# A change to a kernel

A Trainium2 kernel in raw Bass. Each change is traced through the code before it is run; then its result is given, and at the end why.

## The inputs

From the reference program:

~~~python
D_MODEL = 1024
BATCH = 1
SEQ = 256
DEPTH = 2
PLE_DIM = 256
EPS = 1e-6
CHUNK = 64
ROPE_THETA = 10000.0
RET_HEADS = 4
RET_DK = 128
RET_DV = 256
RET_QK = RET_HEADS * RET_DK
RET_V = RET_HEADS * RET_DV
GDN_HEADS = 8
GDN_DK = 128
GDN_DV = 128
GDN_QK = GDN_HEADS * GDN_DK
GDN_V = GDN_HEADS * GDN_DV
GDN_CONV_DIM = 2 * GDN_QK + GDN_V
CONV_WIDTH = 4
D_FF = 2816
N_EXPERTS = 8
TOP_K = 2
D_FF_EXPERT = 1408
N_DENSE = (DEPTH + 1) // 2
N_MOE = DEPTH // 2
OFF_RQ = RET_QK
OFF_RK = OFF_RQ + RET_QK
OFF_RV = OFF_RK + RET_V
OFF_RG = OFF_RV + RET_V
OFF_GQKV = OFF_RG + GDN_CONV_DIM
OFF_GZ = OFF_GQKV + GDN_V
OFF_GA = OFF_GZ + GDN_HEADS
OFF_GB = OFF_GA + GDN_HEADS
OFF_MG_RET = OFF_GB + D_MODEL
D_IN = OFF_MG_RET + D_MODEL
SPLIT_IDX = (OFF_RQ, OFF_RK, OFF_RV, OFF_RG, OFF_GQKV, OFF_GZ, OFF_GA, OFF_GB, OFF_MG_RET)
N_MIXERS = 2
N_A_LAYERS = (DEPTH + 1) // 2
N_B_LAYERS = DEPTH // 2
HG_EXPAND = 128
HG_HEADS = D_MODEL // HG_EXPAND
HG_KDIM = HG_EXPAND
HG_CHUNK = 32
def setup_inputs(seed=0):
    out = dict(first_inputs(seed))
    for name, value in second_inputs(seed + 1).items():
        if name != "x":
            out[name + "_2"] = value
    return out
def setup_inputs(seed=0):
    import zlib
    import numpy as np
    out = dict(_drawn_inputs(seed))
    spreads = {}
    factors = {'norm_ple': 8.0}
    for name, (base, spread) in spreads.items():
        noise = np.random.default_rng([zlib.crc32(name.encode()), seed]).standard_normal(out[name].shape)
        drawn = base * np.exp(spread * noise) if base else spread * noise
        out[name] = jnp.asarray(drawn.astype(out[name].dtype))
    for name, factor in factors.items():
        out[name] = (out[name] * factor).astype(out[name].dtype)
    return out
~~~

## The kernel

This version passes the check below. Parts that the changes do not touch are left out, as marked.

~~~python
from contextlib import ExitStack
import numpy as np
import concourse.bass as bass
from concourse import mybir
F32 = mybir.dt.float32
U32 = mybir.dt.uint32
I32 = mybir.dt.int32
ALU = mybir.AluOpType
ACT = mybir.ActivationFunctionType
AX = mybir.AxisListType.X
P = 128
T = 256
TT = T // P
# ... lines 14 to 19 left out
HALF = 4
# ... lines 21 to 23 left out
GROUPS = (4, 4, 3)
# ... lines 25 to 57 left out
    half = 64
# ... lines 59 to 77 left out
def host_layout(x):
# ... lines 79 to 84 left out
    for l in range(DEPTH):
# ... lines 86 to 91 left out
        b[f"alog{l}"] = np.broadcast_to(x["a_log"][l][None, :], (P, GH))
        b[f"dtb{l}"] = np.broadcast_to(x["dt_bias"][l][None, :], (P, GH))
# ... lines 94 to 101 left out
def build(nc, columns, ins, out, unit_freed):
    ctx = ExitStack()
    with ctx:
        def sb(name, shape, dt=F32):
            return ctx.enter_context(nc.sbuf_tensor(name, shape, dt))
        sems = []
        def sem(name):
            sems.append(ctx.enter_context(nc.semaphore(name)))
            return sems[-1]
        NCOL, NFIRST = ins["small"].shape[1], columns["first"][0]
# ... lines 112 to 120 left out
        def col(name, a=0, b=None):
            o, w = columns[name]
            return small[:, o + a:o + (w if b is None else b)]
        def area(k0, n, **shape):
            v = work[:, int(k0 * 1024):int(k0 * 1024) + n]
            return v
        ident, ones = col("ident"), col("mI", P, T)
        triu = col("mI", 0, P)
        triu_ones = col("mI", 0, T)
        eps, mhalf, mean = col("eps"), col("mhalf"), col("mean")
        used = [0]
        def small_tile(n):
            used[0] += n
            assert used[0] <= 660
            return tiny[:, used[0] - n:used[0]]
        ssum, msq, rstd, rstd2 = small_tile(2), small_tile(2), small_tile(2), small_tile(2)
        gsq = small_tile(2 * KT).rearrange("p (k j) -> p k j", j=2)
        hsum, hms, hrs = small_tile(16), small_tile(16), small_tile(16)
        bst, bag, brs = small_tile(12), small_tile(4), small_tile(2)
        gcol, beta = small_tile(16), small_tile(16)
        gx, gab, gab2 = small_tile(16), small_tile(16), small_tile(16)
        gcn, nea = small_tile(16), small_tile(8)
        gates, lg8, sel8 = (small_tile(16) for _ in range(3))
        nm1, e8, es = small_tile(2), small_tile(16), small_tile(2)
        mod = small_tile(48)
        gmix, gmix2, grow, grow2 = small_tile(8), small_tile(8), small_tile(8), small_tile(8)
        lbe, lbr, lbs, oml = small_tile(8), small_tile(8), small_tile(8), small_tile(8)
        small_in, rest_in, x_in, pos_in = sem("small_in"), sem("rest_in"), sem("x_in"), sem("pos_in")
        crow_in = sem("crow_in")
        slab_in = [sem(f"slab_in{i}") for i in range(R)]
        slab_used = sem("slab_used")
        psum_full = sem("psum_full")
        act_step, dve_step, pool_step = sem("act_step"), sem("dve_step"), sem("pool_step")
        h_new, u_raw, plg_raw, rb_out = sem("h_new"), sem("u_raw"), sem("plg_raw"), sem("rb_out")
        sq_done, sq_sum, ms_done, rstd_done = sem("sq_done"), sem("sq_sum"), sem("ms_done"), sem("rstd_done")
        diag_done, y_part = sem("diag_done"), sem("y_part")
        u_ready, u_mul, u_shift = sem("u_ready"), sem("u_mul"), sem("u_shift")
        nat_ready, t_by_dve, t_by_act = sem("nat_ready"), sem("t_by_dve"), sem("t_by_act")
        rope_in, rope_cos, rope_out = sem("rope_in"), sem("rope_cos"), sem("rope_out")
        rope_tab = sem("rope_tab")
        ret_v, ret_g, ret_s, ret_var, ret_rs = (sem(n) for n in ("ret_v", "ret_g", "ret_s", "ret_var", "ret_rs"))
        conv_in, conv_acc, conv_out, gz_out = sem("conv_in"), sem("conv_acc"), sem("conv_out"), sem("gz_out")
        ab_x, ab_abs, ab_soft, ab_bc, g_ready = sem("ab_x"), sem("ab_abs"), sem("ab_soft"), sem("ab_bc"), sem("g_ready")
        sq_out, nrm_root, qk_norm = sem("sq_out"), sem("nrm_root"), sem("qk_norm")
        v_beta, dec_arg, dec_exp, dec_mask, kb_out, a_out = (
            sem(n) for n in ("v_beta", "dec_arg", "dec_exp", "dec_mask", "kb_out", "a_out"))
# ... lines 167 to 172 stand in the diff
            sem(n) for n in ("rows_out", "pick_act", "pick_dve", "put_act", "put_dve", "rows_act", "rows_dve", "put_done"))
        pk_pick, pk_silu, pk_mul, pk_turn = sem("pk_pick"), sem("pk_silu"), sem("pk_mul"), sem("pk_turn")
        pk_half, slab_late = sem("pk_half"), [sem(f"slab_late{i}") for i in range(R)]
        cond_out, mod_out, y_out = sem("cond_out"), sem("mod_out"), sem("y_out")
        ada_in, ada_sum = [sem(f"ada_in{i}") for i in range(4)], sem("ada_sum")
        hg_q, hg_f, hg_lb, hg_ff, hg_ln, hg_b, hg_exp, hg_mul, hg_nat, hg_a, hg_s, hg_lo = (
            sem(n) for n in ("hg_q", "hg_f", "hg_lb", "hg_ff", "hg_ln", "hg_b", "hg_exp", "hg_mul", "hg_nat", "hg_a", "hg_s", "hg_lo"))
        at_v, at_s, at_p, at_t, at_o, at_lse, at_lo, at_part = (
            sem(n) for n in ("at_v", "at_s", "at_p", "at_t", "at_o", "at_lse", "at_lo", "at_part"))
        y_zero, gate_row, ple_out, plg_out, hg_v, hg_gt, tab_sin = (
            sem(n) for n in ("y_zero", "gate_row", "ple_out", "plg_out", "hg_v", "hg_gt", "tab_sin"))
        up_phase, snap_out, quad_out, w_sum, t_sum = (
            sem(n) for n in ("up_phase", "snap_out", "quad_out", "w_sum", "t_sum"))
        gsq_done, rms_ln, rms_done = sem("gsq_done"), sem("rms_ln"), sem("rms_done")
        down_phase, d_tok, d_sum, y_copy, y_mix, y_new = (
            sem(n) for n in ("down_phase", "d_tok", "d_sum", "y_copy", "y_mix", "y_new"))
        q_phase, q_snap, q_sum, q_out, tq_ready = (
            sem(n) for n in ("q_phase", "q_snap", "q_sum", "q_out", "tq_ready"))
        out_done = sem("out_done")
        block = ctx.enter_context(nc.Block())
        T_ORDER = []
        S_ORDER = []
        for l in range(DEPTH):
            T_ORDER += [f"oret{l}", f"ogdn{l}"]
            S_ORDER += [f"mix{l}", f"ffn{l}", f"ple{l}"]
        S_ORDER += ["final"]
        for l in range(DEPTH):
            T_ORDER += [f"so{l}"]
            S_ORDER += [f"smix{l}", f"spost{l}", f"sffn{l}", f"spostf{l}"]
        COLUMN_ORDER = ["ffn1", "final", "smix0"]
        RMS_ORDER = [n for n in S_ORDER if n not in COLUMN_ORDER]
        RAW_ORDER = ["mix0", "ple0", "mix1", "ffn1", "ple1"]
        U_ORDER = ["mix0", "ffn0", "ple0", "mix1", "ffn1", "ple1"]
        H_ORDER = ["mix0", "ffn0", "ple0", "mix1", "ffn1", "ple1", "final", "smix0", "sffn0", "smix1", "sffn1"]
        def turned(name):
            return T_ORDER.index(name) + 1
        slabs = []
        def slab_list():
            def wide(name, w, k0, n, c0, c):
                slabs.append((name, w[k0:k0 + n * P, c0:c0 + c].rearrange("(k p) c -> p k c", p=P), n, c))
            def linear(name, w, c0, width, kt=KT):
                for j in range(width // 512):
                    for half in range(kt // 4):
                        wide(name, w, half * 512, 4, c0 + j * 512, 512)
            def quad(name, w, c0):
                for j, half in ((1, 1), (0, 0), (1, 0), (0, 1)):
# ... lines 219 to 332 left out
        def tick(s_, by=1):
            ticks[id(s_)] = ticks.get(id(s_), 0) + by
            last[0] = (s_, ticks[id(s_)])
            if s_ is psum_full:
                full_at[current[0]] = last[0]
            return s_
# ... lines 339 to 350 left out
        def full(eng, name):
            eng.wait_ge(*full_at[name])
            return ps[slot_of[name]]
        def free(name):
            freed_now[name] = (name_of[id(last[0][0])], last[0][1])
# ... lines 356 to 359 left out
        def dstep(dve, i_):
            steps["dve"] += 1
            i_.then_inc(tick(dve_step), 1)
            dve.wait_ge(dve_step, steps["dve"])
# ... lines 364 to 377 left out
        def linear_t(pe, slab, unit, src=uT, first=None, early=False, between=None, ready=None):
            acc = take_unit(pe, unit)
            for half in range(2):
# ... lines 381 to 383 left out
                for m in range(4):
                    mm = linear_t_tile(pe, acc, w, half, m, src, first if m == 0 else None)
# ... lines 386 to 392 left out
        def linear_t_tile(pe, acc, w, half, m, src, first=None):
            for k in range(4):
                if first is not None:
                    u_wait(pe, first, half * 4 + k)
                mm = pe.matmul(acc[:, m * T:(m + 1) * T], w[:, k, m * P:(m + 1) * P],
                               src[:, half * 4 + k, :], start=(half == 0 and k == 0 and m % 2 == 0),
                               stop=(half == 1 and k == 3), skip_group_check=True)
            return mm
        def linear_n(pe, slab, unit, src=uT, halves=2):
            acc = take_unit(pe, unit)
            for half in range(halves):
                w = take_slab(pe, slab)
                for t in range(TT):
                    for k in range(4):
                        mm = pe.matmul(acc[:, t * 512:(t + 1) * 512], src[:, half * 4 + k, t * P:(t + 1) * P],
# ... lines 408 to 418 left out
        def token_blocks(src):
            return [[src[:, 4 * a:4 * a + 4, t * P:(t + 1) * P] for t in range(TT)] for a in range(2)]
# ... lines 421 to 423 left out
        def quad_phases_pe(pe, slab, natural, src=uT, sums=tq, sums_ready=None, first=None, s1=None, before_last=None,
# ... lines 425 to 436 left out
            (B11, B12), (B21, B22) = token_blocks(src)
# ... lines 438 to 536 left out
        def quad_add_dve(dve, slab, which, snaps, dst):
# ... lines 538 to 544 left out
            elif dst.shape[1] == KT:
# ... lines 546 to 571 left out
        def token_quad_dve(dve, name, src=uT, sums=tq):
            (B11, B12), (B21, B22) = token_blocks(src)
# ... lines 574 to 605 left out
        def sq_act(act, name, i, src):
            a, b = PARTS[i]
            act.activation(flat8(squares(name))[:, a * T:b * T], src, ACT.Square).then_inc(tick(sq_done), 1)
        def sq_block_act(act, name, i, src):
            act.activation(block_of(squares(name), i), block_of(src, i), ACT.Square).then_inc(tick(sq_done), 1)
# ... lines 611 to 677 left out
        def root_of_act(act, name):
# ... lines 679 to 681 left out
            act.activation(rbs, rbs, ACT.Exp, scale=-0.5).then_inc(tick(rms_done), 1)
# ... lines 683 to 697 left out
        def turn_pe(pe, name, src):
            pe.wait_ge(nat_ready, T_ORDER.index(name) + 1)
            for half in range(2):
                acc = take_unit(pe, f"t{half}{name}")
                for k in range(4):
                    for t in range(TT):
                        a = (half * 4 + k) * P
                        mm = pe.transpose(acc[:, k * T + t * P:k * T + (t + 1) * P], src[:, t, a:a + P], ident)
                mm.then_inc(tick(psum_full), 1)
        def turn_half_pe(pe, name, src, half):
            acc = take_unit(pe, f"t{half}{name}")
            for k in range(4):
                for t in range(TT):
                    a = (half * 4 + k) * P
                    mm = pe.transpose(acc[:, k * T + t * P:k * T + (t + 1) * P], src[:, t, a:a + P], ident)
            mm.then_inc(tick(psum_full), 1)
        def halves_pe(pe, name, src, lo_ready, lo_n, slab, unit, dst, early=False):
            pe.wait_ge(lo_ready, lo_n)
            turn_half_pe(pe, name, src, 0)
# ... lines 717 to 729 left out
            pe.wait_ge(nat_ready, turned(name))
            turn_half_pe(pe, name, src, 1)
# ... lines 732 to 736 left out
        def turn_lo_act(act, name, dst, gain):
            acc = full(act, f"t0{name}")
            for k in range(4):
                i_ = act.activation(dst[:, k, :], acc[:, k * T:(k + 1) * T], ACT.Identity, scale=gain[:, k:k + 1])
# ... lines 741 to 759 left out
        def turn_act(act, name, dst, gain, shift=None, same=False):
            unit = f"t1{name}"
            acc = full(act, unit)
            for k in range(4):
                g = gain[:, 0:1] if same else gain[:, 4 + k:5 + k]
                b = 0.0 if shift is None else shift[:, 4 + k:5 + k]
                i_ = act.activation(dst[:, 4 + k, :], acc[:, k * T:(k + 1) * T], ACT.Identity, bias=b, scale=g)
# ... lines 767 to 826 left out
        def rope_pool(pool, n, dst, cos, ready=None):
            pool.wait_ge(*((rope_in, n + 1) if ready is None else ready))
            pool.tensor_tensor(dst.rearrange("p (a t) -> p a t", a=4), rope_x[n % 2].rearrange("p (a t) -> p a t", a=4),
                               cos.unsqueeze(1).broadcast_to([P, 4, T]), ALU.mult).then_inc(tick(rope_cos), 1)
        def rope_dve(dve, n, dst, sin, half, scale=None, ready=None):
# ... lines 832 to 834 left out
            for a in (0, half):
                b = half - a
                i_ = dve.tensor_tensor(rope_tmp[a:a + half].rearrange("p (a t) -> p a t", a=4),
                                       rope_x[n % 2][b:b + half].rearrange("p (a t) -> p a t", a=4),
                                       sin[b:b + half].unsqueeze(1).broadcast_to([half, 4, T]), ALU.mult)
# ... lines 840 to 842 left out
            if scale is not None:
                dstep(dve, i_)
                d4 = dst.rearrange("p (a t) -> p a t", a=4)
                i_ = dve.tensor_tensor(d4, d4, scale.unsqueeze(1).broadcast_to([P, 4, T]), ALU.mult)
# ... lines 847 to 851 left out
        o_gdn = area(6, 2048).rearrange("p (t d) -> p t d", t=TT)
# ... lines 853 to 873 left out
        hsqr = area(19, 1024)
# ... lines 875 to 923 left out
        def mixer_tail_pe(pe, l):
# ... lines 925 to 966 left out
            halves_pe(pe, f"ogdn{l}", o_gdn, gdn_lo, l + 1, f"brgdn{l}", f"brgdn{l}", oT)
# ... lines 968 to 972 left out
        def beside_pe(pe, l, i):
# ... lines 974 to 976 left out
            src = oT if name == "brret" else uT
# ... lines 978 to 984 left out
            mm = linear_t_tile(pe, ps[slot_of[unit]], beside_slab[0], part, m, src)
# ... lines 986 to 988 left out
        def solve_pe(pe, l, half):
            def spread(n):
                i = l * GH + n
                pe.wait_ge(ab_bc, i + 1)
                acc = take_unit(pe, f"sp{l}{n}")
                b = bc[n % 2]
                pe.matmul(acc[:, 0:T], b[:, 0, :], triu_ones, start=True, stop=False)
                pe.matmul(acc[:, P:T], b[:, 1, :], triu, start=False, stop=True)
                pe.matmul(acc[:, 512:640], b[:, 2, :], ident, start=True, stop=True)
                pe.matmul(acc[:, 640:768], b[:, 3, :], ident, start=True, stop=True).then_inc(tick(psum_full), 1)
# ... lines 999 to 1009 left out
            h0 = half * HALF
            spread(h0)
            for n in range(h0, h0 + HALF):
                if n + 1 < h0 + HALF:
                    spread(n + 1)
                gram(n)
                for i in range(2):
                    beside_pe(pe, l, 24 * half + 2 * (n - h0) + i)
# ... lines 1018 to 1046 left out
            for i in range(HALF):
                mm = pe.matmul(acc[:, i * P:(i + 1) * P], XT[:, i, :], vb[:, 0, (h0 + i) * P:(h0 + i + 1) * P],
# ... lines 1049 to 1052 left out
            for i in range(HALF):
# ... lines 1054 to 1057 left out
            for i in range(HALF):
                mm = pe.matmul(acc[:, i * P:(i + 1) * P], XT[:, HALF + i, :], vb[:, 1, (h0 + i) * P:(h0 + i + 1) * P],
# ... lines 1060 to 1063 left out
            for i in range(HALF):
# ... lines 1065 to 1070 left out
        def mixer_act(act, l):
# ... lines 1072 to 1096 left out
            conv_tap_act(act, l, 2, gk)
            conv_tap_act(act, l, 3, gk)
            quad_snaps(act, gv, conv_snaps, ("P4", "P1"))
            root_act(act, l, 1)
            conv_silu(act, l, 2)
            square_act(act, l, 2)
            quad_snaps(act, gv, conv_snaps, ("P5", "P6"))
            root_act(act, l, 2)
            conv_silu(act, l, 3)
            square_act(act, l, 3)
            conv_tap_act(act, l, 4, gv)
            conv_tap_act(act, l, 5, gv)
            quad_snaps(act, gz, conv_snaps, ("P4",))
            act.activation(nea, col(f"alog{l}"), ACT.Exp).then_inc(tick(ab_abs), 1)
            quad_snaps(act, gz, conv_snaps, ("P1",))
            conv_silu(act, l, 4)
            act.wait_ge(ab_x, l + 1)
            astep(act, act.activation(gab, gx, ACT.Abs))
            astep(act, act.activation(gab2, gab, ACT.Exp, scale=-1.0))
            act.activation(gab, gab2, ACT.Ln, bias=1.0).then_inc(tick(ab_soft), 1)
            acc = full(act, f"ab{l}")
            act.activation(gbeta[:, :, 2:4], acc[:, 0:32].rearrange("p (t c) -> p c t", t=TT)[:, 8:16, :], ACT.Sigmoid).then_inc(tick(ab_soft), 1)
            quad_snaps(act, gz, conv_snaps, ("P5", "P6"))
            root_act(act, l, 3)
            conv_silu(act, l, 5)
            quad_done(act, gz)
            act.activation(o_gdn, o_gdn, ACT.Silu).then_inc(tick(gz_out), 1)
            turn_act(act, f"oret{l}", oT, col(f"ret_gn{l}"))
            for half in range(2):
                s = 2 * l + half
                for n in range(half * HALF, half * HALF + HALF):
                    i = l * GH + n
                    act.wait_ge(dec_arg, i + 1)
                    act.activation(dec[n % 2], dec[n % 2], ACT.Exp).then_inc(tick(dec_exp), 1)
                if half == 0:
                    merge_gate_act(act, l, "ret", 0)
                for lev in range(1, 7):
                    unit = f"m{lev}{l}{half}"
                    i_ = act.activation(MS.rearrange("p n c -> p (n c)"), full(act, unit)[:, :], ACT.Copy)
                    i_.then_inc(tick(m_out), 1)
                    free(unit)
                    if half == 1 and lev == 2:
                        merge_gate_act(act, l, "gdn", 0)
                merge_gate_act(act, l, ("ret", "gdn")[half], 1)
                for j, u in enumerate((U1, U2)):
                    unit = f"u{j + 1}{l}{half}"
                    i_ = act.activation(u, full(act, unit)[:, 0:512], ACT.Copy)
                    i_.then_inc(tick(u_out), 1)
                    free(unit)
                act.activation(hsqr, full(act, f"o{l}{half}")[:, :], ACT.Square).then_inc(tick(hn_sq), 1)
            turn_lo_act(act, f"ogdn{l}", oT, col(f"gdn_gn{l}").broadcast_to([P, KT]))
        def merge_gate_act(act, l, br, j):
            unit = f"mg{br}{l}{j}"
            acc = full(act, unit)
            if br == "ret" and j == 1:
                act.wait_ge(merged_out, 4 * l + 1)
            act.activation(sg[2 * (br == "gdn") + j], acc[:, :], ACT.Sigmoid).then_inc(tick(sig_out), 1)
            free(unit)
        def last_tap_act(act, l, j, src):
            w = col(f"conv{l}")
            for a in range(4):
                i_ = act.activation(cacc[j % 2][:, a, :], src[:, a, :], ACT.Copy,
                                    scale=w[:, (4 * j + a) * 4 + 3:(4 * j + a) * 4 + 4])
            return i_
        def conv_tap_act(act, l, j, slab):
            n = 6 * l + j
            if j >= 2:
                act.wait_ge(conv_acc, n - 1)
                act.wait_ge(conv_out, n - 1)
            act.wait_ge(q_out, 4 * quad_no[slab] + 2 * (j % 2) + 2)
            last_tap_act(act, l, j, cin[j % 2][:, :, 3:259]).then_inc(tick(conv_in, 2), 2)
        def conv_silu(act, l, j):
            act.wait_ge(conv_acc, 6 * l + j + 1)
            act.activation(cv[:, 4 * j:4 * j + 4, :], cacc[j % 2], ACT.Silu).then_inc(tick(conv_out), 1)
        def square_act(act, l, j):
            act.wait_ge(conv_out, 6 * l + j + 1)
            if j >= 2:
                act.wait_ge(*full_at[f"nrm{l}{j - 2}"])
            act.activation(sq[j % 2], cv[:, 4 * j:4 * j + 4, :].rearrange("p a t -> p (a t)"), ACT.Square).then_inc(tick(sq_out), 1)
        def root_act(act, l, j):
            unit = f"nrm{l}{j}"
            acc = full(act, unit)
            if 4 * l + j >= 1:
                act.wait_ge(qk_norm, 4 * l + j)
            i_ = act.activation(root, acc[:, :], ACT.Ln, bias=eps)
            astep(act, i_)
            free(unit)
            act.activation(root, root, ACT.Exp, scale=-0.5).then_inc(tick(nrm_root), 1)
        def mixer_dve(dve, l):
            if l == 0:
                raw_dve(dve, "mix0", 0, KT)
                for i in range(3):
                    sq_dve(dve, "mix0", i)
            spread_dve(dve, f"mix{l}")
            for half in range(2):
                dve.wait_ge(slab_used, raw_used[f"mix{l}"] - 1 + half)
                rescale_dve(dve, 4 * half, 4 * half + 4)
            if l == 0:
                dve.wait_ge(rest_in, 16)
# ... lines 1196 to 1204 left out
            dve.nop().then_inc(tick(ret_v), 1)
# ... lines 1206 to 1208 left out
            def retention(what):
# ... lines 1210 to 1237 left out
                if n == RET_H - 1:
                    dve.nop().then_inc(tick(nat_ready), 1)
# ... lines 1240 to 1264 left out
            def add(slab, *which):
                for w in which:
                    if slab in (gk, gv) and w[1] == "1":
                        dve.wait_ge(conv_acc, 6 * l + 2 * (slab == gv) + int(w[0]))
                    quad_add_dve(dve, slab, w, snap_buffers(24 if slab == gq else 0), o_gdn if slab == gz else conv_dst)
# ... lines 1270 to 1298 left out
            dve.tensor_tensor(g2(gx), ga, col(f"dtb{l}").unsqueeze(1).broadcast_to([P, TT, GH]), ALU.add).then_inc(tick(ab_x), 1)
# ... lines 1300 to 1308 left out
            i_ = dve.scalar_tensor_tensor(gbeta[:, :, 0:2].rearrange("p c t -> p t c"), g2(gx), -1.0,
                                     nea.unsqueeze(1).broadcast_to([P, TT, GH]), ALU.mult, ALU.mult)
# ... lines 1311 to 1317 left out
            for t in range(TT):
                unit = f"v{l}{t}"
                acc = full(dve, unit)
                i_ = dve.tensor_tensor(vb[:, t, :].rearrange("p (n c) -> p n c", c=P), acc[:, :].rearrange("p (n c) -> p n c", c=P),
                                       gbeta[:, :, 2 + t].unsqueeze(2).broadcast_to([P, GH, P]), ALU.mult)
# ... lines 1323 to 1331 left out
            turn_hi_dve(dve, f"ogdn{l}", oT, col(f"gdn_gn{l}").broadcast_to([P, KT]))
# ... lines 1333 to 1338 left out
            add_h(dve, [f"wo{l}{j}" for j in range(2)], f"ffn{l}")
        def merge_dve(dve, l, br, j):
            unit = f"br{br}{l}{j}"
            i = 4 * l + 2 * (br == "gdn") + j
            acc = full(dve, unit)
            dve.wait_ge(sig_out, i + 1)
            if i:
                dve.wait_ge(merged_out, i)
            m = merged[:, 4 * j:4 * j + 4, :].rearrange("p k t -> p (k t)")
            gate = sg[2 * (br == "gdn") + j]
            if br == "ret":
                dve.tensor_tensor(m, acc[:, :], gate, ALU.mult).then_inc(tick(merged_out), 1)
                free(unit)
            else:
                dstep(dve, dve.tensor_tensor(btmp, acc[:, :], gate, ALU.mult))
                free(unit)
                dve.tensor_tensor(m, m, btmp, ALU.add).then_inc(tick(merged_out), 1)
        def add_h(dve, units, following):
            for i, (a, b) in enumerate(PARTS):
                unit = units[a // 4]
                if i == 1:
                    dve.wait_ge(*bank_at[unit])
                    acc = ps[slot_of[unit]]
                else:
                    acc = full(dve, unit)
                hh = flat8(h)[:, a * T:b * T]
                dve.tensor_tensor(hh, hh, acc[:, (a % 4) * T:(a % 4 + b - a) * T], ALU.add).then_inc(tick(h_new), 1)
                if i in (0, 3):
                    free(unit)
                if i == 0 and following in RAW_ORDER:
                    raw_dve(dve, following, 0, 4)
                if i < 2:
                    sq_dve(dve, following, i)
            if following == "ffn1":
                raw_dve(dve, following, 4, KT)
            sq_dve(dve, following, 2)
            if following in RAW_ORDER and following != "ffn1":
                raw_dve(dve, following, 4, KT)
        def solve_dve(dve, l, half):
            s = 2 * l + half
            h0 = half * HALF
            def decay(n):
                unit = f"sp{l}{n}"
                acc = full(dve, unit)
                d = dec[n % 2]
                dve.tensor_scalar(d[:, 0:T], acc[:, 0:T], gcn[:, n:n + 1], 0.0, ALU.subtract, ALU.min)
# ... lines 1385 to 1394 stand in the diff
                dve.tensor_tensor(AT[:, n - h0, :], acc[:, 0:384], decS[n % 2], ALU.mult).then_inc(tick(a_out), 1)
                dve.tensor_tensor(QK[:, n - h0, :], acc[:, 512:896], decI[n % 2], ALU.mult).then_inc(tick(a_out), 1)
                free(unit)
            if half == 1:
                merge_dve(dve, l, "ret", 1)
            dve.wait_ge(c_out, 7 * s + 1)
            idb = ident.unsqueeze(1).broadcast_to([P, 8, P])
            dve.tensor_tensor(XT, idb, CT, ALU.subtract).then_inc(tick(x_out), 1)
            unit = f"x0{l}{half}"
            i_ = dve.tensor_copy(X.rearrange("p n c -> p (n c)"), full(dve, unit)[:, :])
            i_.then_inc(tick(x_out), 1)
            free(unit)
            xf, xtf = X.rearrange("p n c -> p (n c)"), XT.rearrange("p n c -> p (n c)")
            for lev in range(1, 7):
                if lev < 6:
                    unit = f"p{lev}{l}{half}"
                    acc = full(dve, unit)
                    i_ = dve.tensor_tensor(xf, xf, acc[:, :], ALU.subtract)
                    i_.then_inc(tick(x_out), 1)
                    free(unit)
                unit = f"q{lev}{l}{half}"
                acc = full(dve, unit)
                i_ = dve.tensor_tensor(xtf, xtf, acc[:, :], ALU.subtract)
                i_.then_inc(tick(x_out), 1)
                free(unit)
                if half == 0 and lev == 2:
                    merge_dve(dve, l, "ret", 0)
            unit = f"r{l}{half}"
            acc = full(dve, unit)
            v = vb[:, 1, half * 512:(half + 1) * 512]
# ... lines 1425 to 1447 stand in the diff
        def heads_pool(pool, n, k0, k1):
            pool.wait_ge(hn_ms, n + 1)
            pool.tensor_tensor(hrs[:, k0:k1], hms[:, k0:k1], mhalf[:, k0:k1], ALU.pow).then_inc(tick(hn_rs), 1)
        def mixer_pool(pool, l):
            if l == 0:
                pool.wait_ge(rest_in, 16)
            for j in range(2):
                rope_pool(pool, 2 * l + j, qk_ret[:, j * 1024:(j + 1) * 1024], col("cos1"))
            for n in range(RET_H):
                pool.wait_ge(ret_var, 4 * l + n + 1)
                pool.tensor_tensor(brs, brs, mhalf[:, 0:2], ALU.pow).then_inc(tick(ret_rs), 1)
            pool.wait_ge(g_ready, l + 1)
            def spread(n):
                if l * GH + n >= 2:
# ... lines 1462 to 1479 stand in the diff
                        pool.wait_ge(x_out, 13 * s + 1)
                    if lev >= 2:
                        pool.wait_ge(m_out, 6 * s + lev - 1)
                    m = col(f"mg{lev}").unsqueeze(1).broadcast_to([P, HALF, P])
                    pool.tensor_tensor(CT[:, 0:HALF, :], AT[:, :, 0:P], m, ALU.mult)
# ... lines 1485 to 1491 stand in the diff
        gbc = area(4, TT * 3 * P).rearrange("p (t r c) -> p t r c", t=TT, c=P)
        FFNS = [("ffn0", DENSE_E), ("ffn1", N_WIDE + len(SOLO)), ("sffn0", DENSE_E), ("sffn1", DENSE_E)]
        w_sums = [area(17 + 2 * k, 2048) for k in range(4)]
        def quad_area(name):
            if name == "ffn1":
                return area(12, 1024), area(13, 512), area(4, 512), area(13.5, 512), area(15.25, 512)
            return area(6, 1024), area(5.5, 512), area(7, 512), area(7.5, 512), area(8, 512)
        hid_all = area(0, DENSE_T * T).rearrange("p (a t) -> p a t", t=T)
        def hid_of(name, e, g):
            if name == "ffn1":
                return hid[g][:, 0:GROUPS[g], :]
            t0 = e * FE + sum(GROUPS[:g])
            return hid_all[:, t0:t0 + GROUPS[g], :]
        def token_sums(name):
            x = area(10, 2048) if name == "ffn1" else xn.rearrange("p t d -> p (t d)")
            return [x[:, 512 * i:512 * (i + 1)].rearrange("p (k t) -> p k t", t=P) for i in range(4)]
        QUAD0 = {"ffn0": 0, "ffn1": 6, "sffn0": 6 + 3 * N_WIDE, "sffn1": 12 + 3 * N_WIDE}
        WIDE = {name_: N_WIDE if name_ == "ffn1" else e_ for name_, e_ in FFNS}
        C_PHASES, SNAPS, QUADS = 7, 4, 3
        def quad_slabs(name, e, g):
            m0 = ffn_at[name][0] + (unit_slab(("up", e, g)) if name == "ffn1" else 4 * (3 * e + g))
            return {q: m0 + i for i, q in enumerate(("g0", "u0", "u1", "g1"))}
        def quad_order(name, e, g):
            first = ("P1", "P2", "P4") if name != "ffn1" and e + g == 0 else ("P1", "P4", "P2")
            return first + ("P6", "P5", "P7", "P3")
        def late_wait(pe, m):
            n0 = ffn_at["ffn1"][0]
            pe.wait_ge(slab_late[m % R], 16 * sum(n0 + j <= m and (n0 + j) % R == m % R for j in halved_slabs()))
        def slab_view(m, w):
            return ring[:, m % R, 0:4 * w].rearrange("p (k c) -> p k c", c=w)
        def quad_up_pe(pe, name, e, g):
            G, n, w = QUAD0[name] + 3 * e + g, GROUPS[g], GROUPS[g] * P
            at = quad_slabs(name, e, g)
            gate_bank, up_bank = ffn_at[name][1][0:2]
            a, b, c, d = gate_bank[:, 0:512], gate_bank[:, 512:1024], up_bank[:, 0:512], up_bank[:, 512:1024]
            lo = [uT[:, 0:4, t * P:(t + 1) * P] for t in range(TT)]
            hi = [uT[:, 4:8, t * P:(t + 1) * P] for t in range(TT)]
            T1, T2, T3, T4 = token_sums(name)
            S1, S2, S3, S4 = (s_[:, 0:4 * w].rearrange("p (k c) -> p k c", c=w) for s_ in w_sums)
            first = e + g == 0
            def product(acc, weights, x, start, u0=None, freed_slabs=0):
                for m in range(n):
                    for k in range(4):
                        if u0 is not None and m == 0:
                            u_wait(pe, name, u0 + k)
# ... lines 1537 to 1619 left out
        def quad_up_dve(dve, name, e, g, before_last=None, after_last=None):
# ... lines 1621 to 1644 left out
            if name == "ffn1":
                dstep(dve, dve.tensor_tensor(sil[:, 0:n * T], sil[:, 0:n * T], both_t[:, 0:n * T], ALU.mult))
                i_ = dve.tensor_tensor(hid[g][:, 0:n, :], sil[:, 0:n * T].rearrange("p (a t) -> p a t", t=T),
                                       gateb[:, e:e + 1, :].broadcast_to([P, n, T]), ALU.mult)
# ... lines 1649 to 1821 left out
        def ffn_dve(dve, name, gain, shift=None):
# ... lines 1823 to 1826 left out
            if name in ADA_IN:
                dve.wait_ge(cond_out, ADA_IN[name] + 1)
                dve.nop().then_inc(tick(ada_sum, ADA_B), ADA_B)
# ... lines 1830 to 2173 left out
        def moe_act(act):
# ... lines 2175 to 2182 left out
            for t in range(TT):
                act.activation(u_rows[:, t, :], full(act, f"rows{t}")[:, :], ACT.Identity,
                               scale=rstd[:, t:t + 1]).then_inc(tick(rows_out), 1)
# ... lines 2186 to 2223 left out
        def moe_dve(dve):
# ... lines 2225 to 2234 left out
            other, own = l2.unsqueeze(2).broadcast_to(full4), l2.unsqueeze(3).broadcast_to(full4)
            dve.tensor_tensor(four(gt4), other, own, ALU.is_gt)
            dstep(dve, dve.tensor_tensor(four(eq4), other, own, ALU.is_equal))
            low = col("low").rearrange("p (r e) -> p r e", e=EXPERTS).unsqueeze(1).broadcast_to(full4)
# ... lines 2239 to 2255 left out
            dstep(dve, dve.tensor_tensor(cmp8, key.unsqueeze(1).broadcast_to(full3), key.unsqueeze(2).broadcast_to(full3), ALU.is_gt))
            dstep(dve, dve.tensor_reduce(rank8, cmp8, AX, ALU.add))
            dstep(dve, dve.tensor_tensor(oh8, rank8.unsqueeze(1).broadcast_to(full3),
                                         col("order", 0, 8).unsqueeze(2).broadcast_to(full3), ALU.is_equal))
            dstep(dve, dve.tensor_tensor(ix8, oh8, col("order", 0, 8).unsqueeze(1).broadcast_to(full3), ALU.mult))
            dstep(dve, dve.tensor_reduce(ixs, ix8, AX, ALU.add))
            dve.tensor_copy(by_rank, ixs).then_inc(tick(rt_idx), 1)
            oh4 = oh8.unsqueeze(1).broadcast_to(full4)
            per_e = lambda x: x.rearrange("p (t e) -> p t e", t=TT).unsqueeze(2).broadcast_to(full4)
# ... lines 2265 to 2330 left out
        def moe_pool(pool):
            stat_pool(pool, "ffn1")
            pool.wait_ge(rt_l, 1)
            pool.tensor_copy(gbc, pg[:, :, 0:N_WIDE].unsqueeze(3).broadcast_to([P, TT, N_WIDE, P])).then_inc(tick(gate_b), 1)
# ... lines 2335 to 2393 left out
        def ple_dve(dve, l):
# ... lines 2395 to 2402 left out
            dve.tensor_tensor(plg[:, 0:4, :], acc[:, :].rearrange("p (k t) -> p k t", t=T),
                              rbs.unsqueeze(1).broadcast_to([P, 4, T]), ALU.mult).then_inc(tick(plg_raw), 1)
# ... lines 2405 to 2477 left out
        def postf_act(act, name, vec):
            n = 4 * int(name[-1])
            ready_root_act(act)
            def scaled(i):
                for k in range(*PARTS[i]):
                    i_ = act.activation(yg_ffn[:, k, :], y_of[:, k, :], ACT.Identity, scale=vec[:, k:k + 1])
# ... lines 2484 to 2492 left out
        def post_act(act, name, units, vec):
# ... lines 2494 to 2503 left out
            def scaled(i):
                acc = ps[slot_of[units[PARTS[i][0] // 4]]]
                for k in range(*PARTS[i]):
                    i_ = act.activation(yg_mix[:, k, :], acc[:, k % 4 * T:(k % 4 + 1) * T], ACT.Identity, scale=vec[:, k:k + 1])
# ... lines 2508 to 2519 left out
        def post_dve(dve, name, following):
# ... lines 2521 to 2526 left out
            for i, (a, b) in enumerate(PARTS):
                c = slice(a * T, b * T)
                dve.wait_ge(y_out, base + i + 1)
                i_ = dve.tensor_tensor(yg[:, a:b, :], yg[:, a:b, :], rbs.unsqueeze(1).broadcast_to([P, b - a, T]), ALU.mult)
# ... lines 2531 to 2548 left out
        S = [area(k, 1024).rearrange("p (n c) -> p n c", c=P) for k in (20, 2, 3, 4, 5, 14, 15, 21)]
# ... lines 2550 to 2613 left out
        def hgrn_act(act):
# ... lines 2615 to 2622 left out
            for j in range(2):
                act.activation(flat(hk, j), flat(hf, j), ACT.Sigmoid, scale=-1.0).then_inc(tick(hg_f), 1)
# ... lines 2625 to 2630 left out
            for j in range(2):
                act.wait_ge(hg_b, 2 * j + 1)
                act.activation(flat(hf, j), flat(hb, j), ACT.Exp).then_inc(tick(hg_exp), 1)
                act.activation(flat(ki, j), flat(hb, j), ACT.Exp, scale=-1.0).then_inc(tick(hg_exp), 1)
# ... lines 2635 to 2642 left out
            for t in range(TT):
                act_sq = full(act, f"ho{t}")
                for part in ((0, 1024),) if t == 0 else ((0, 512), (512, 1024)):
                    act.activation(hsq2[t][:, part[0]:part[1]], act_sq[:, part[0]:part[1]], ACT.Square).then_inc(tick(hn_sq), 1)
            turn_lo_act(act, "so0", oT, col("hgng"))
            post_act(act, "spost0", ["wo0", "wo1"], grow)
        def hgrn_dve(dve):
# ... lines 2650 to 2679 left out
            for j in range(2):
# ... lines 2681 to 2686 left out
                dve.tensor_tensor(ke[:, 4 * j:4 * j + 4, :].rearrange("p n (c s) -> p (n c) s", s=HG_C),
                                  bj[:, :, HG_C - 1:HG_C].broadcast_to([P, 4 * NC, HG_C]), bj, ALU.subtract).then_inc(tick(hg_b), 1)
# ... lines 2689 to 2691 left out
            dve.nop().then_inc(tick(hg_v), 1)
# ... lines 2693 to 2705 left out
            for t in range(TT):
                unit = f"ha{t}"
                acc = full(dve, unit)
                m = col("hg").bitcast(U32).unsqueeze(1).broadcast_to([P, GH, P])
                dve.copy_predicated(aT[:, t], m, acc[:, :].rearrange("p (n c) -> p n c", c=P)).then_inc(tick(hg_a), 1)
                free(unit)
            def state(c):
# ... lines 2713 to 2720 left out
                dstep(dve, dve.tensor_tensor(s_tmp, S[c], lasts[:, :, c:c + 1].broadcast_to([P, GH, P]), ALU.mult))
# ... lines 2722 to 2724 left out
            def head_sums(n, t, h0, h1):
                k = hcol[n]
                dve.wait_ge(hn_sq, n + 1)
                dstep(dve, dve.tensor_reduce(hsum[:, k:k + h1 - h0], hsq2[t][:, h0 * P:h1 * P].rearrange("p (n c) -> p n c", c=P), AX, ALU.add))
                dve.tensor_scalar(hms[:, k:k + h1 - h0], hsum[:, k:k + h1 - h0], 1.0 / P, EPS, ALU.mult, ALU.add).then_inc(tick(hn_ms), 1)
            def head_gate(n, t, h0, h1, ready):
# ... lines 2731 to 2733 left out
                heads = lambda x: x[:, h0 * P:h1 * P].rearrange("p (n c) -> p n c", c=P)
                i_ = dve.tensor_tensor(heads(hsq2[t]), heads(acc), hrs[:, k:k + h1 - h0].unsqueeze(2).broadcast_to([P, h1 - h0, P]), ALU.mult)
# ... lines 2736 to 2739 left out
                i_ = dve.tensor_tensor(hg[:, t, h0 * P:h1 * P], hg[:, t, h0 * P:h1 * P], hsq2[t][:, h0 * P:h1 * P], ALU.mult)
                dstep(dve, i_)
                if ready is not None:
                    dve.nop().then_inc(tick(ready), 1)
# ... lines 2744 to 2748 left out
            head_sums(5, 1, 0, HALF)
            head_sums(6, 1, HALF, GH)
            head_gate(5, 1, 0, HALF, hg_lo)
            head_gate(6, 1, HALF, GH, nat_ready)
# ... lines 2753 to 2874 left out
        def attn_dve(dve):
# ... lines 2876 to 2891 left out
            w4 = lambda x: x.rearrange("p (n t) -> p t n", t=TT).unsqueeze(3)
            pair_of = lambda x, j: x[:, :, j * 256:(j + 1) * 256].rearrange("p t (n c) -> p t n c", c=P)
            def pair_exponents(j):
# ... lines 2895 to 2899 left out
                dve.tensor_tensor(w_pair(wg, j), m.unsqueeze(1).broadcast_to([P, 3, 4]), w_pair(nmx, j),
                                  ALU.subtract).then_inc(tick(at_part), 1)
            def pair_weights(j):
# ... lines 2903 to 2915 left out
                dstep(dve, dve.tensor_tensor(w_pair(wg, j), w_pair(wg, j), s_.unsqueeze(1).broadcast_to([P, 3, 4]), ALU.mult))
                for g in range(2):
                    o = pair_of(ao[g], j)
                    i_ = dve.tensor_tensor(o, o, w4(wg[:, g * 16 + 4 * j:g * 16 + 4 * j + 4]).broadcast_to([P, TT, 2, P]), ALU.mult)
# ... lines 2920 to 2925 left out
            for what, g, j, p in AT_SEQ:
# ... lines 2927 to 2948 left out
                elif what == "s":
# ... lines 2950 to 2954 left out
                    m = col(f"at{g}").unsqueeze(1).broadcast_to([P, 2, 384])
# ... lines 2956 to 2966 left out
                elif what == "o":
# ... lines 2968 to 2973 left out
                    src = acc[:, :].rearrange("p (t n c) -> p t n c", t=TT, c=P)[:, :, 0:2, :]
                    dst = ao[g][:, :, j * 256:(j + 1) * 256].rearrange("p t (n c) -> p t n c", c=P)
                    i_ = dve.tensor_tensor(dst, src, w4((wg if g == 2 else rz)[:, c:c + 4]).broadcast_to([P, TT, 2, P]), ALU.mult)
                    i_.then_inc(tick(at_o), 1)
                    free(unit)
                    if g == 2:
                        dve.wait_ge(at_o, 2 * PAIRS + j + 1)
                        i_ = dve.tensor_tensor(pair_of(ao[0], j), pair_of(ao[0], j), pair_of(ao[2], j), ALU.add)
                        if j % 2:
                            i_.then_inc(tick(nat_ready if j == 3 else at_lo), 1)
# ... lines 2984 to 3007 left out
        def _(act):
# ... lines 3009 to 3019 left out
            act.nop().then_inc(tick(silu_out), 1)
# ... lines 3021 to 3025 left out
        def _(dve):
# ... lines 3027 to 3037 left out
            dve.nop().then_inc(tick(hid_out), 1)
# ... lines 3039 to 3065 left out
        def ffn_load(sp, e, slot, piece, gate, up, down, half=None):
            what, a, b = piece
            if what == "d":
                lo, hi = (0, b) if half is None else (half, half + 1)
                dst = ring[:, slot, lo * D:hi * D].rearrange("p (k c) -> p k c", c=D)
                src = down(e, (a + lo) * P, (hi - lo) * P).rearrange("a (k p) c -> p (a k) c", p=P)
            else:
# ... lines 3073 to 3075 left out
                src = (gate if what == "g" else up)(e, b * 512, sum(GROUPS[:a]) * P, w)[:, lo * P:hi * P, :]
                src = src.rearrange("a (k p) c -> p (a k) c", p=P)
            sp.dma_start(dst, src).then_inc((slab_late if half else slab_in)[slot], 16)
# ... lines 3079 to 3108 left out
        def _(sp):
            sp.dma_start(flat8(h), ins["x"]).then_inc(x_in, 16)
            n = 0
            for name, src, kt, c in slabs[:slab_n[0]]:
                if src is not None:
# ... lines 3114 to 3118 left out
                    sp.dma_start(dst, src).then_inc(slab_in[n % R], 16)
# ... lines 3120 to 3143 left out
def layout(inputs):
# ... lines 3145 to 3147 left out
    for k, v in blocks.items():
        columns[k] = (at, v.shape[1])
        at += v.shape[1]
# ... lines 3151 to 3154 left out
    arrays["crow"] = np.ascontiguousarray(np.broadcast_to(x["c_2"], (P, D)))
# ... lines 3156 to 3159 left out
    arrays["pos"] = np.ascontiguousarray(np.broadcast_to(x["positions_2"], (P, T)))
    return arrays, columns
def kernel(**inputs):
# ... lines 3163 to 3165 left out
    def write(nc, freed):
        ins = {k: nc.dram_tensor(f"in_{k}", a.shape, mybir.dt.from_np(a.dtype), kind="ExternalInput").ap()
# ... lines 3168 to 3176 left out
~~~

## The check

Each version is built for the chip and then run in the instruction-level simulator with its race detector on. The run must end, and the outputs must be finite and agree with the reference within bounds. A version can fail by a data race, a semaphore race, a deadlock, NaN or inf, wrong values, a read of memory that it has not written, or a refusal by the build. The simulator fills memory that was never written with NaN and refuses most reads of bytes that still belong to an earlier tile. The race detector takes semaphore waits and drains, with what follows from them, as order. Queue order serves between TensorE's matmuls and transposes, except in the row-tile case below; on another engine it does not order a compute instruction's write after an earlier compute instruction's read, whatever the distance. It also counts as data races, when nothing orders them, two engines on one PSUM bank and 32-partition quadrant, reads included; two matmuls from different row tiles of one tiling mode into one bank and quadrant; and two Pool instructions in which different Q7 cores both read or both write the same 16 partitions, the cores being counted from each operand's start partition. A wait on an engine's compute instruction covers its earlier compute instructions. Most reads of SBUF or PSUM bytes last written under another tensor's name are refused, padding included.

## Change 1, to the kernel above

~~~diff
--- before.py
+++ after.py
@@ -167,6 +167,7 @@
         c_out, x_out, m_out, u_out, r_out = (sem(n) for n in ("c_out", "x_out", "m_out", "u_out", "r_out"))
         hn_sq, hn_ms, hn_rs = sem("hn_sq"), sem("hn_ms"), sem("hn_rs")
         sig_out, merged_out, gdn_lo = sem("sig_out"), sem("merged_out"), sem("gdn_lo")
+        o_gated = sem("o_gated")
         silu_out, hid_out, gate_b = sem("silu_out"), sem("hid_out"), sem("gate_b")
         rt_l, rt_nm, rt_e, rt_m, rt_idx, rt_sel = (sem(n) for n in ("rt_l", "rt_nm", "rt_e", "rt_m", "rt_idx", "rt_sel"))
         rows_out, pick_act, pick_dve, put_act, put_dve, rows_act, rows_dve, put_done = (
@@ -1385,10 +1386,16 @@
                 dve.tensor_scalar(d[:, T:384], acc[:, P:T], gcn[:, GH + n:GH + n + 1], 0.0, ALU.subtract, ALU.min).then_inc(tick(dec_arg), 1)
                 dve.tensor_tensor(kb[n % 2], cv[:, 8 + n, :], acc[:, 512:768], ALU.mult).then_inc(tick(kb_out), 1)
                 free(unit)
+            o = [o_gdn[:, :, i * 512:(i + 1) * 512].rearrange("p t (n c) -> p t n c", c=P) for i in range(2)]
             decay(h0)
             for n in range(h0, h0 + HALF):
                 if n + 1 < h0 + HALF:
                     decay(n + 1)
+                if n == HALF:
+                    head_mean_dve(dve, s - 1, hsqr)
+                if n == HALF + 1:
+                    head_scale_dve(dve, s - 1, o[0])
+                    dve.nop().then_inc(tick(gdn_lo), 1)
                 unit = f"gr{l}{n}"
                 acc = full(dve, unit)
                 dve.wait_ge(dec_mask, 2 * (l * GH + n) + 2)
@@ -1425,23 +1432,28 @@
             i_ = dve.tensor_tensor(v, v, acc[:, 0:512], ALU.subtract)
             i_.then_inc(tick(r_out), 1)
             free(unit)
-            o = o_gdn[:, :, half * 512:(half + 1) * 512].rearrange("p t (n c) -> p t n c", c=P)
             if half == 0:
                 dve.wait_ge(gz_out, l + 1)
-            head_norm_dve(dve, s, f"o{l}{half}", o, hsqr)
-            dve.nop().then_inc(tick(nat_ready if half else gdn_lo), 1)
-        def head_norm_dve(dve, n, unit, gated, hsqr):
+            unit = f"o{l}{half}"
+            acc = full(dve, unit)
+            dstep(dve, dve.tensor_tensor(o[half], o[half], acc[:, :].rearrange("p (t n c) -> p t n c", n=4, c=P), ALU.mult))
+            if half == 1:
+                head_mean_dve(dve, s, hsqr)
+            else:
+                dve.wait_ge(hn_sq, s + 1)
+                dve.nop().then_inc(tick(o_gated), 1)
+            free(unit)
+            if half == 1:
+                head_scale_dve(dve, s, o[1])
+                dve.nop().then_inc(tick(nat_ready), 1)
+        def head_mean_dve(dve, n, hsqr):
             dve.wait_ge(hn_sq, n + 1)
             dstep(dve, dve.tensor_reduce(hsum[:, 0:8], hsqr.rearrange("p (n c) -> p n c", c=P), AX, ALU.add))
             dve.tensor_scalar(hms[:, 0:8], hsum[:, 0:8], 1.0 / P, EPS, ALU.mult, ALU.add).then_inc(tick(hn_ms), 1)
+        def head_scale_dve(dve, n, gated):
             dve.wait_ge(hn_rs, n + 1)
-            acc = full(dve, unit)
-            i_ = dve.tensor_tensor(hsqr.rearrange("p (n c) -> p n c", c=P), acc[:, :].rearrange("p (n c) -> p n c", c=P),
-                                   hrs[:, 0:8].unsqueeze(2).broadcast_to([P, 8, P]), ALU.mult)
-            dstep(dve, i_)
-            free(unit)
-            src = hsqr.rearrange("p (t n c) -> p t n c", n=4, c=P) if len(gated.shape) == 4 else hsqr.rearrange("p (n c) -> p n c", c=P)
-            dstep(dve, dve.tensor_tensor(gated, gated, src, ALU.mult))
+            scale = hrs[:, 0:8].rearrange("p (t n) -> p t n", t=TT).unsqueeze(3).broadcast_to([P, TT, 4, P])
+            dstep(dve, dve.tensor_tensor(gated, gated, scale, ALU.mult))
         def head_norm_pool(pool, n):
             pool.wait_ge(hn_ms, n + 1)
             pool.tensor_tensor(hrs[:, 0:8], hms[:, 0:8], mhalf[:, 0:8], ALU.pow).then_inc(tick(hn_rs), 1)
@@ -1462,18 +1474,21 @@
                     pool.wait_ge(kb_out, l * GH + n - 1)
                 pool.tensor_copy(bc[n % 2], gbeta[:, n, :].unsqueeze(2).broadcast_to([P, 4, P])).then_inc(tick(ab_bc), 1)
             spread(0)
+            spread(1)
             for half in range(2):
                 s = 2 * l + half
                 h0 = half * HALF
                 for n in range(h0, h0 + HALF):
                     i = l * GH + n
-                    if n + 1 < h0 + HALF:
+                    if h0 < n < h0 + HALF - 1:
                         spread(n + 1)
                     pool.wait_ge(dec_exp, i + 1)
                     if i >= 2:
                         pool.wait_ge(a_out, 2 * (i - 1))
                     pool.tensor_tensor(decI[n % 2], dec[n % 2], col("mI"), ALU.mult).then_inc(tick(dec_mask), 1)
                     pool.tensor_tensor(decS[n % 2], dec[n % 2], col("mS"), ALU.mult).then_inc(tick(dec_mask), 1)
+                    if n == HALF:
+                        head_norm_pool(pool, s - 1)
                 pool.wait_ge(a_out, 2 * (l * GH + h0 + HALF))
                 for lev in range(7):
                     if lev == 1:
@@ -1485,7 +1500,9 @@
                     pool.tensor_tensor(CT[:, HALF:8, :], AT[:, :, T:384], m, ALU.mult).then_inc(tick(c_out), 1)
                 if half == 0:
                     spread(HALF)
-                head_norm_pool(pool, s)
+                    spread(HALF + 1)
+                else:
+                    head_norm_pool(pool, s)
         sil = area(16, 1024)
         hid = [area(k, 1024).rearrange("p (a t) -> p a t", a=4) for k in range(3)]
         gateb = area(3, 3 * T).rearrange("p (e t) -> p e t", t=T)
~~~

### Trace

1. The diff, hunk by hunk.
- Semaphore hunk: adds `o_gated`.
- `solve_dve`, gram loop: builds `o`, two `[P, 2, 4, 128]` views of `o_gdn`. At `n == HALF` it calls `head_mean_dve(dve, s - 1, hsqr)`. At `n == HALF + 1` it calls `head_scale_dve(dve, s - 1, o[0])` and increments `gdn_lo`.
- `solve_dve`, tail: `o[half]` is multiplied in place by the PSUM unit `o{l}{half}`. For half 1 the mean follows, and for half 0 a wait on `hn_sq` and an increment of `o_gated`. Then comes `free(unit)`, and for half 1 the scale and `nat_ready`.
- `head_norm_dve` is split into `head_mean_dve` (hsqr, hsum, hms) and `head_scale_dve` (hrs, o_gdn). The PSUM read leaves both.
- `mixer_pool`: `spread(1)` and `spread(HALF + 1)` move earlier, and the loop condition becomes `h0 < n < h0 + HALF - 1`. `head_norm_pool(pool, s - 1)` for half 0 moves to after the masks of `n == HALF`.

2. Does the new loop on Pool still spread each head once? For l = 0, spreads 0 and 1 come first. In half 0, n=0 gives none, n=1 gives spread(2), n=2 gives spread(3), n=3 gives none. The end of half 0 gives spreads 4 and 5; n=5 gives 6 and n=6 gives 7. That is each of 0..7 once, in the order in which `spread` on TensorE asks for `ab_bc` `i + 1`.

3. Can `bc[n % 2]` be overwritten too early? spread(n) waits for `kb_out` at `l * GH + n - 1`. spread(5) at l = 0 waits for 4, so decay(3) has consumed the product of bc 3. spread(6) waits for 5, which decay(4) supplies at the start of half 1. At l = 1, spread(1) waits for 8, reached by decay(7) of layer 0. The old buffers are protected by the same wait, which now simply sits earlier on the queue.

4. Does the deferred norm of half 0 form a cycle? On VectorE at half 1: decay(4), decay(5), `head_mean_dve` with `hn_sq` >= 2l + 1, then gram 4. ScalarE posts that `hn_sq` before the exponentials of heads 4..7. Pool at n = 4 waits for `dec_exp`, writes the masks, then waits for `hn_ms` 2l + 1, which VectorE posts before it needs mask 4. Pool then goes to spread(6), so decay(6) at n = 5 can run, and `head_scale_dve` finds `hn_rs` 2l + 1. No engine in the printed lines waits on a later step of its own.

5. Are `hms` and `hrs` reused safely? VectorE writes `hms` for half 1 only after passing `dve.wait_ge(hn_rs, n + 1)` for half 0, so Pool's read of `hms` is over. Pool writes `hrs` for half 1 after `hn_ms` of half 1, and the scale of half 0 had ended in a `dstep` by then.

6. Is `hsqr` kept long enough? It must survive from ScalarE's Square of half 0 to the reduction at n = 4. ScalarE next writes it under the name `hsqr` on `o{l}1`, whose `r` input VectorE posts after that reduction. Whether other buffers share `area(19, 1024)` in that span is decided in part by lines left out.

7. Are the shapes and the algebra right? `acc` is viewed as `(t n c)` with n = 4, which is 2·4·128 = 1024 columns. `hrs[:, 0:8]` as `(t n)` broadcast on c matches the old head order. Gate times o times scale is only reordered. Each VectorE instruction has at most one PSUM tensor input, since `o[half]` is in SBUF.

8. What does the removed `head_norm_dve` take with it? Its order was: wait `hn_sq`, reduce, post `hn_ms`, wait `hn_rs`, then `full(dve, unit)` and the multiply that reads PSUM. So VectorE's read of `o{l}{half}` came after `hn_sq`, hence after ScalarE's read of that same unit. The new order is `acc = full(dve, unit)`, then the `tensor_tensor` on `acc[:, :]`, and only afterwards `head_mean_dve` or `dve.wait_ge(hn_sq, s + 1)`.

9. Who else reads the unit? ScalarE, with `act.activation(hsqr, full(act, f"o{l}{half}")[:, :], ACT.Square).then_inc(tick(hn_sq), 1)`. This line is printed and unchanged. `full` is `eng.wait_ge(*full_at[name])` and the return of the slot, so both engines wait for the same `psum_full` value and both are then released.

10. Does another line order the two? For l = 0, half = 0, VectorE ahead of its read waits for `gz_out` 1, posted by ScalarE before its solve loop; that does not cover the later Square. ScalarE's last waits before the Square are for units u1, u2 and o. TensorE can make o after VectorE's `r_out`, but VectorE's gating multiply follows that. Nothing makes ScalarE wait for this multiply: `o_gated` comes after the `hn_sq` wait, so it cannot precede the Square. The `dstep` inside makes VectorE wait on itself only.

11. So both engines read 1024 fp32 columns, two 2 KiB banks on all 128 partitions, unordered. The Trainium skill's page on PSUM says that two engines on one bank and 32-partition quadrant at once raise `PSUM_COLLISION`, a ScalarE read against a VectorE read included. The check counts reads likewise. The waits that follow protect only the freeing of the slot, not the overlap.

12. Half 1 repeats the fault: `head_mean_dve` waits for `hn_sq` 2l + 2 only after the multiply. The new `o_gated` itself is sound: the nop follows a `dstep` and the `hn_sq` wait, so the slot's release covers both readers.

13. Weighing: the Pool reordering, the scalars and the slot release close. The PSUM reads of `o{l}{half}` by ScalarE and VectorE are unordered at the first half of layer 0, whatever the schedule. The forecast is a data race, a PSUM bank conflict between those two reads.

Verdict before the run: it fails with a data race (chance of passing: 4 in 100).

### Result

The version failed with a data race.

~~~text
PsumBankConflict: PSUM bank conflict (core 0): Activation READ(ps2) and the earlier DVE READ(ps2) both use PSUM bank 4, partitions 0-31, and nothing orders them: the earlier instruction is DVE instruction #245 and engine Activation is only synchronized with DVE instructions through #244.
Prior Instruction I-13072 : DVE TensorTensor wait:S[psum_full]>=49 out=[dt.float32@work_set+6144:[[26624, 128], [1024, 2], [1, 512]]] in=[dt.float32@work_set+6144:[[26624, 128], [1024, 2], [1, 512]], dt.float32@ps2_set:[[1024, 128], [1, 1024]]] op=AluOpType.mult  update:S[dve_step]++1
Current Instruction I-11432 : ACT Activation wait:S[psum_full]>=49 out=[dt.float32@work_set+19456:[[26624, 128], [1, 1024]]] in=[dt.float32@ps2_set:[[1024, 128], [1, 1024]], 0, 1, 0] func=ActivationFunctionType.Square  update:S[hn_sq]++1
~~~

## Trying a fix

Steps 8 to 11 found this fault: DVE #245, the gating multiply, and ScalarE's Square both read `ps2` (bank 4, partitions 0-31) after `psum_full` 49, unordered. The multiply can be made to follow `hn_sq` `s + 1`; waiting ahead of it also mends half 1, which step 12 names.

~~~diff
--- before.py
+++ after.py
@@ -1437,9 +1437,9 @@
             unit = f"o{l}{half}"
             acc = full(dve, unit)
+            dve.wait_ge(hn_sq, s + 1)
             dstep(dve, dve.tensor_tensor(o[half], o[half], acc[:, :].rearrange("p (t n c) -> p t n c", n=4, c=P), ALU.mult))
             if half == 1:
                 head_mean_dve(dve, s, hsqr)
             else:
-                dve.wait_ge(hn_sq, s + 1)
                 dve.nop().then_inc(tick(o_gated), 1)
             free(unit)
~~~

The wait puts ScalarE's read of each `o{l}{half}` before VectorE's, in both halves and layers. The Square needs only the full unit and earlier `u_out` work, so no cycle appears. The slot's release still follows both reads, because `o_gated` and `hn_ms` come after the wait and the `dstep`. What remains is the longer life of `hsqr` in `area(19, 1024)`, where a sharer in left-out lines could show a second fault. Chance of passing: 87 in 100.

The patched version passed the check.

The run confirms that waiting on `hn_sq` before the multiply orders both reads, in both halves and layers; the patched version was not run on a chip. The patch cures the fault. It gives up any overlap of the gating multiply with the Square, even in different banks, while the deferred norm and the Pool order stay. No run tested the two edits apart.

## Why change 1 failed

Two engines may not be in one PSUM bank and 32-partition quadrant at once, even when both only read. The Trainium skill's PSUM page and the check's rules both say so. Before the change, the `hn_sq` and `hn_rs` waits ahead of VectorE's read kept the two apart. A chip run in which the reads overlap would raise `PSUM_COLLISION`, mostly with wrong data (not run).

The trace in hindsight. The forecast was right. Steps 8 to 10 decided it, and they hold. The message confirms step 9's shared `psum_full` value. Step 12's second site, the same overlap in half 1, has not been reported by any run; the patched version removes it, since its `hn_sq` wait stands for both halves. Its pass, with the Pool order and the deferred norm kept, settles for the simulator the doubts of steps 2 to 6. Step 6 rested partly on left-out lines about what shares `area(19, 1024)`.

To carry over. When a change moves one engine's PSUM read ahead of a semaphore wait, check whether that wait also kept it apart from another engine's access, reads included, to the same bank and quadrant. Two readers on different engines released by one matmul's increment need an order of their own, or must keep to different banks or different quadrants.
